# A change to a kernel

A Trainium2 kernel in raw Bass. Each change is traced through the code before it is run; then its result is given, and at the end why.

## The inputs

From the reference program:

~~~python
D_MODEL = 1024
BATCH = 1
SEQ = 512
DEPTH = 1
MEM_LEN = 256
D_MIX = D_MODEL
SSD_DIM = D_MIX // 2
SSD_HEAD_DIM = 64
SSD_HEADS = SSD_DIM // SSD_HEAD_DIM
SSD_GROUPS = 2
SSD_STATE = 64
CONV_K = 4
CHUNK = 128
SB_DIM = D_MIX - SSD_DIM
SB_HEAD_DIM = 64
SB_HEADS = SB_DIM // SB_HEAD_DIM
Q_BLOCK = 128
XA_HEADS = 4
XA_HEAD_DIM = 128
XA_DIM = XA_HEADS * XA_HEAD_DIM
D_FF = 4 * D_MODEL
EPS = 1e-5
GN = SSD_GROUPS * SSD_STATE
CONV_DIM = SSD_DIM + 2 * GN
IN_DIM = SSD_DIM + CONV_DIM + SSD_HEADS + 3 * SB_DIM
DEPTH_2 = 2
CHUNK_2 = 64
N_META = 16
N_MIXERS = 2
EPS_2 = 1e-6
GLA_HEADS = 4
GLA_KEY = D_MODEL // 2
GLA_DK = GLA_KEY // GLA_HEADS
GLA_DV = D_MODEL // GLA_HEADS
GLA_GATE_RANK = 16
GLA_TAU = 16.0
GLA_IN = 2 * GLA_KEY + 2 * D_MODEL
ATT_HEADS = 8
ATT_HEAD_DIM = D_MODEL // ATT_HEADS
KV_LATENT = 256
IDX_HEADS = 8
IDX_DIM = 64
TOPK_MAX = 256
DSA_IN = ATT_HEADS * ATT_HEAD_DIM + KV_LATENT + IDX_HEADS * IDX_DIM + IDX_DIM + IDX_HEADS
REL_BUCKETS = 32
def setup_inputs(seed=0):
    out = dict(first_inputs(seed))
    for name, value in second_inputs(seed + 1).items():
        if name != "x":
            out[name + "_2"] = value
    return out
def setup_inputs(seed=0):
    import zlib
    import numpy as np
    out = dict(_drawn_inputs(seed))
    spreads = {}
    factors = {'norm_xa_g': 8.0, 'norm_mem_g': 6.289, 'dsa_g_kv_2': 4.302}
    for name, (base, spread) in spreads.items():
        noise = np.random.default_rng([zlib.crc32(name.encode()), seed]).standard_normal(out[name].shape)
        drawn = base * np.exp(spread * noise) if base else spread * noise
        out[name] = __import__('jax').numpy.asarray(drawn.astype(out[name].dtype))
    for name, factor in factors.items():
        out[name] = (out[name] * factor).astype(out[name].dtype)
    return out
~~~

## The kernel

This version passes the check below. Parts that the changes do not touch are left out, as marked.

~~~python
from contextlib import ExitStack
import numpy as np
import concourse.bass as bass
from concourse import mybir
F32 = mybir.dt.float32
F32R = mybir.dt.float32r
ALU = mybir.AluOpType
ACT = mybir.ActivationFunctionType
AX = mybir.AxisListType
P = 128
D = 1024
KD = D // P
S1 = 512
META = 16
T2 = S1 + META
# ... lines 16 to 93 left out
def build(nc, weights, x_t, mem_t, meta_t, cols, consts, w_a2b, rel_t, rel_dram, w_sums, out):
# ... lines 95 to 97 left out
    with ctx:
# ... lines 99 to 103 left out
        def sem(name):
            if name not in sems:
                sems[name] = ctx.enter_context(nc.semaphore(name))
            return sems[name]
# ... lines 108 to 145 left out
        aux = pb("aux", [P, 4, 512])
# ... lines 147 to 200 left out
        p_t = sb("p_t", [P, 2, 4, S1], scope=after_v)
# ... lines 202 to 233 left out
        p_meta_t = sb("p_meta_t", [META, 2, S1], scope=c_parts)
# ... lines 235 to 239 left out
        seen_bias = sb("seen_bias", [P, 2, sum(META + P * n for n in range(1, 5))], scope=phase)
# ... lines 241 to 266 left out
        def h_tile(k, n):
            return wide(h, k, n) if n == T2 else one(h, k, META, T2)
# ... lines 269 to 417 left out
        def pe_linear(pe, L, hi, lo, first=0, ready=None, after=None, k_banks=1, between=None, first_unit=0,
                      deep=False):
            def unit(j, i):
# ... lines 421 to 425 left out
                if L.token_major:
                    width = UNIT // L.kc
                    starts = [0, META, META + P, META + 2 * P, META + 3 * P] if L.n == T2 else \
# ... lines 429 to 492 left out
        def act_evacuate(act, L, tile, after=None):
# ... lines 494 to 501 left out
        def act_splits(act, L, after=None):
# ... lines 503 to 516 left out
        def dve_evacuate(dve, L, tile, after=None):
# ... lines 518 to 594 left out
        def act_residual(act, L, N, after=None, splits_from=0):
# ... lines 596 to 661 left out
        def pool_final(pool):
# ... lines 663 to 672 left out
            for t in (KD - 2, KD - 1):
                nc.gpsimd.tensor_tensor(h[:, t, META:T2], h[:, t, META:T2], scale_d[:, 0:S1], ALU.mult)\
# ... lines 675 to 702 left out
        def dve_final(dve):
# ... lines 704 to 710 left out
            for t in range(0, KD - 2, 2):
                dve.wait_ge(sem("out_gained"), t + 2)
                nc.vector.tensor_tensor(h[:, t:t + 2, META:T2], h[:, t:t + 2, META:T2],
# ... lines 714 to 785 left out
        def dve_root(dve, N):
            n = N.n + N.first
            dve.wait_ge(sem("square_root"), N.roots0 + 1)
            if len(N.slots) == 2:
# ... lines 790 to 792 left out
                for metas in (scale_d[:, 0:META], scale_tok[:, 0, 0:1]):
# ... lines 794 to 819 left out
            def sem(self, what):
                return sem(f"norm_{what}")
# ... lines 822 to 886 left out
        def h1(k):
            return h[:, k, META:T2]
# ... lines 889 to 899 left out
        TOK = [(0, META)] + [(META + P * i, P) for i in range(4)]
        l_mix = LaterNorm(S1, EPS1, 0, tile_of(h, S1, META), gain_of("g_mix"), tile_of(x_hi, S1), tile_of(x_lo, S1),
# ... lines 902 to 909 left out
        l_xa = LaterNorm(S1, EPS1, 0, tile_of(h, S1, META), gain_of("g_xa"), *v_parts(S1))
        l_ff = LaterNorm(S1, EPS1, 0, tile_of(h, S1, META), gain_of("g_ff"), *v_parts(S1), quad=True)
        l_mix0 = LaterNorm(S1, EPS2, META, tile_of(h, S1, META), lambda k: g_fin_mix0[:, bass.ds(k, 1)],
                           *v_parts(S1, META), slots=(0, 1), square_scale=gain_of("g_fin"), tokens=TOK)
        l_ffn0 = LaterNorm(T2, EPS2, 0, tile_of(h, T2), gain_of("g_ffn0"), *v_parts(T2), quad=True)
        l_mix1 = LaterNorm(T2, EPS2, 0, tile_of(h, T2), gain_of("g_mix1"), *v_parts(T2), tokens=TOK)
        l_ffn1 = LaterNorm(S1, EPS2, 0, tile_of(h, S1, META), gain_of("g_ffn1"), *v_parts(S1), quad=True)
        l_fin = LaterNorm(S1, EPS2, 0, tile_of(h, S1, META), None, None, None)
# ... lines 918 to 1210 left out
        def pool_mixed_add(pool, t):
            pool.wait_ge(sem("fill_taken"), WA_FILL + t + 1)
            nc.gpsimd.tensor_tensor(h[:, t, META:T2], h[:, t, META:T2], tmp[:, 2 + t % 2, 0:S1], ALU.add)\
# ... lines 1214 to 1455 left out
        def cross_logits(hd, t, n=1):
# ... lines 1457 to 1576 left out
        def dve_cross(dve):
# ... lines 1578 to 1590 left out
            def normalized(hd):
                dve.wait_ge(sem("xa_exp"), hd + 1)
                link(dve, nc.vector.reciprocal(x_stat[:, hd, 0, :], x_stat[:, hd, 2, :]))
                nc.vector.tensor_tensor(xp[:, hd % 2, :, :], xp[:, hd % 2, :, :],
                                        spread(x_stat[:, hd, 0, :], [P, 4, MEM]), ALU.mult).then_inc(sem("xa_p"), 1)
# ... lines 1596 to 1605 left out
            normalized(0)
# ... lines 1607 to 1609 left out
            normalized(1)
            taken(3)
            normalized(2)
# ... lines 1613 to 1615 left out
            normalized(3)
# ... lines 1617 to 1714 left out
        def act_relu2(act, L, after=None):
# ... lines 1716 to 1760 left out
        def dve_relu2(dve, L, after=None):
# ... lines 1762 to 1834 left out
        GCHUNK = [(0, 0, META)] + [(1 + c // 2, 64 * (c % 2), 64) for c in range(8)]
# ... lines 1836 to 1885 left out
        def dve_gla_projections(dve):
            def first_block_out():
                link(dve, nc.vector.reciprocal(rstd[:, META:T2], rstd[:, META:T2]))
                for t in range(KD):
                    ins = nc.vector.scalar_tensor_tensor(h[:, t, META:T2], h[:, t, META:T2], param("g_fin", t),
                                                         rstd[:, META:T2], ALU.mult, ALU.mult)
# ... lines 1892 to 1940 left out
        GSPLIT = META + 2 * P
# ... lines 1942 to 2098 left out
        def act_swiglu(act, L, after=None):
# ... lines 2100 to 2135 left out
        def dve_swiglu(dve, L, after=None):
# ... lines 2137 to 2243 left out
        KEYS = [META + P * n for n in range(5)]
        BLOCK = [(0, META)] + [(META + P * i, P) for i in range(4)]
# ... lines 2246 to 2338 left out
        def pool_latent_lo(pool):
            for c in range(2):
                pool.wait_ge(sem("c_hi"), c + 1)
                nc.gpsimd.tensor_tensor(c_lo[:, c, :], c_t[:, c, :], c_hi[:, c, :].bitcast(F32), ALU.subtract)\
                    .then_inc(sem("c_lo"), 1)
        def act_keys_values(act):
            act_evacuate(act, DK, lambda j, i, m, s: nc.scalar.activation(
                half(k_all[:, m, :]), psum_tile(s, T2), ACT.Copy))
            nc.scalar.preload_act_table(ACT.Exp)
            act_evacuate(act, DV, lambda j, i, m, s: nc.scalar.activation(
                v_all[0:TOK[m][1], m, :].rearrange("p (x n) -> p x n", x=2), lin[s][0:TOK[m][1], :, :], ACT.Copy),
                after={(0, 4): lambda: [act_exp(act, 0, n) for n in (1, 2)]})
        HEADS = 8
        SEEN_AT = [0] + [sum(KEYS[1:n]) for n in TILES]
        def logits_in(n):
            return (None, lin[0][:, 0, 0:KEYS[1]], lin[0][:, 0, KEYS[1]:KEYS[1] + KEYS[2]],
                    lin[0][:, 1, 0:KEYS[3]], lin[1][:, :, 0:HALF])[n]
        def first_logits_in(n):
            return (None, aux[:, 0, 0:KEYS[1]], aux[:, 0, KEYS[1]:KEYS[1] + KEYS[2]],
                    aux[:, 1, 0:KEYS[3]])[n]
        def seen(hd, n):
            return seen_bias[:, hd % 2, SEEN_AT[n]:SEEN_AT[n] + KEYS[n]]
        def pool_bias_load(pool, hd):
            shifted = bass.AP(tensor=rel_dram.tensor, offset=hd * P * VEC + P - 1, ap=[[VEC - 1, P], [1, T2]])
            pool.dma_start(rel_bias[:, hd % 2, :], shifted).then_inc(sem(f"bias_loaded{hd % 2}"), 16)
        def pool_bias_first(pool):
            pool.wait_ge(sem("rel_kept"), 16)
            pool_bias_load(pool, 0)
            pool_bias_load(pool, 1)
        def seen_sum(eng, hd, n):
            at = REL0 - BLOCK[n][0]
            return eng.tensor_tensor(seen(hd, n), rel_bias[:, hd % 2, at:at + KEYS[n]], scores_of(n), ALU.add)
        def pool_attend(pool):
            pool.wait_ge(sem("at_logits_read"), 3)
            for hd in range(1, HEADS):
                pool.wait_ge(sem(f"bias_loaded{hd % 2}"), 16 * (hd // 2 + 1))
                for n in TILES:
                    if hd == 1:
                        pool.wait_ge(sem("masks_ready"), n)
                    else:
                        pool.wait_ge(sem("at_logits_read"), 4 * (hd - 1) + n - 2)
                    seen_sum(nc.gpsimd, hd, n).then_inc(sem("seen_ready"), 1)
                if hd == 1:
                    pool.wait_ge(sem("at_logits_read"), 4)
                    pool_bias_load(pool, 2)
                if hd + 2 < HEADS:
                    pool.wait_ge(sem("seen_ready"), 4 * hd)
                    pool_bias_load(pool, hd + 2)
        def pe_first_logits(pe):
            slot, before, _ = AQ.tile(0, 0, 0)
            pe.wait_ge(sem(f"lin_taken{slot}"), before + 1)
            slot, before, _ = DK.tile(0, 0, 0)
            pe.wait_ge(sem(f"lin_taken{slot}"), before + 1)
            for n in (1, 2, 3):
                mm = nc.tensor.matmul(first_logits_in(n), aq_t[:, 0, queries(n)], k_all[:, 0, 0:KEYS[n]],
                                      start=True, stop=True)
                if n > 1:
                    mm.then_inc(sem("at_logits"), 2 if n == 2 else 1)
        def pe_attend(pe):
            def logits(hd, tiles):
                if hd:
                    pe.wait_ge(sem("at_logits_read"), 4 * (hd - 1) + tiles[-1])
                for n in tiles:
                    for x, (a, b) in enumerate(((0, HALF), (HALF, T2)) if n == 4 else ((0, KEYS[n]),)):
                        o = logits_in(n)[:, x, :] if n == 4 else logits_in(n)
                        mm = nc.tensor.matmul(o, aq_t[:, hd, queries(n)], k_all[:, hd, a:b], start=True, stop=True)
                mm.then_inc(sem("at_logits"), len(tiles))
            def turned(hd, n):
                m = 4 * hd + n - 1
                pe.wait_ge(sem("at_p"), m + 1)
                if m >= 2:
                    pe.wait_ge(sem("at_pt"), m - 1)
                if hd and n == 1:
                    pe.wait_ge(sem("at_meta_pt"), hd)
                for b in range(n + 1):
                    k0, kn = BLOCK[b]
                    o = aux[0:kn, 3, queries(n)] if b == 0 else aux[:, 1 + n % 2, queries(b)]
                    mm = nc.tensor.transpose(o, tmp[:, n - 1, k0:k0 + kn], const("ident"))
                mm.then_inc(sem("at_turned"), 1)
            def mix(hd, blocks):
# ... lines 2419 to 2424 stand in the diff
                    if b == 0:
                        nc.tensor.matmul(aux[:, 0, :], v_all[0:META, 0, d], p_meta_t[:, hd % 2, :],
                                         start=True, stop=False)
                        continue
                    q0 = (b - 1) * P
                    mm = nc.tensor.matmul(aux[:, 0, q0:S1], v_all[:, b, d], p_t[:, hd % 2, b - 1, q0:S1],
                                          start=False, stop=(b == 4))
                if blocks[-1] == 4:
                    mm.then_inc(sem("at_o"), 1)
            pe.wait_ge(sem("lin_taken1"), DV.tiles_end // 2)
            logits(0, (4,))
            for hd in range(HEADS):
                more = hd + 1 < HEADS
                turned(hd, 1)
                if hd == 0:
                    wait_taken(pe, DV)
                if more:
                    logits(hd + 1, (1, 2))
                if hd == 0:
                    pe.wait_ge(sem("at_logits_read"), 3)
                turned(hd, 2)
                if hd:
                    mix(hd - 1, (0, 1))
                turned(hd, 3)
                if more:
                    logits(hd + 1, (3,))
                if hd:
                    mix(hd - 1, (2, 3, 4))
                turned(hd, 4)
                if more:
                    logits(hd + 1, (4,))
            mix(HEADS - 1, (0, 1, 2, 3, 4))
        def act_exp(act, hd, n):
            act.wait_ge(sem("at_max"), 4 * hd + n)
            t, st = tmp[:, n - 1, 0:KEYS[n]], at_stat[:, n - 1, :]
            nc.scalar.activation(t, t, ACT.Exp, bias=st[:, 1:2], accum_out=st[:, 2:3])\
                .then_inc(sem("at_exp"), 1)
        def act_attend(act):
            def exp(hd, n):
                act_exp(act, hd, n)
            def turned(hd, n):
# ... lines 2466 to 2478 stand in the diff
            exp(0, 3)
            exp(0, 4)
            for hd in range(HEADS):
                more = hd + 1 < HEADS
                turned(hd, 1)
                turned(hd, 2)
                if more:
                    exp(hd + 1, 1)
                turned(hd, 3)
                if more:
                    exp(hd + 1, 2)
                if hd:
                    output(hd - 1)
                turned(hd, 4)
                if more:
                    exp(hd + 1, 3)
                    exp(hd + 1, 4)
            output(HEADS - 1)
        def dve_attend(dve):
            def biased(hd, n):
                m = 4 * hd + n - 1
                t, st = tmp[:, n - 1, 0:KEYS[n]], at_stat[:, n - 1, :]
                dve.wait_ge(sem("at_logits"), m + 1)
                if hd:
                    dve.wait_ge(sem("seen_ready"), m - 3)
                    dve.wait_ge(sem("at_turned"), m - 3)
                nc.vector.scalar_tensor_tensor(as_bank(t, n), (logits_in if hd or n == 4 else first_logits_in)(n),
                                               scale_tok[:, 2, n:n + 1],
                                               as_bank(seen(hd, n), n), ALU.mult, ALU.add)\
                    .then_inc(sem("at_logits_read"), 1)
                dve.wait_ge(sem("at_logits_read"), m + 1)
                nc.vector.tensor_reduce(st[:, 1:2], t, AX.X, ALU.max, negate=True).then_inc(sem("at_max"), 1)
            def normalized(hd, n):
                m = 4 * hd + n - 1
                t, st = tmp[:, n - 1, 0:KEYS[n]], at_stat[:, n - 1, :]
                dve.wait_ge(sem("at_exp"), m + 1)
                link(dve, nc.vector.reciprocal(st[:, 3:4], st[:, 2:3]))
                nc.vector.tensor_scalar(t, t, st[:, 3:4], None, ALU.mult).then_inc(sem("at_p"), 1)
            def output_lo(hd):
                dve.wait_ge(sem("at_hi"), hd + 1)
                nc.vector.tensor_tensor(x_lo[:, hd, 0:S1], aux[:, 0, :], x_hi[:, hd, 0:S1].bitcast(F32), ALU.subtract)\
                    .then_inc(sem("at_lo"), 1)
            dve.wait_ge(sem("bias_loaded0"), 16)
            for n in TILES:
                if n == 4:
                    normalized(0, 1)
                    normalized(0, 2)
                dve_mask(dve, n)
                dve.wait_ge(sem("masks_ready"), n)
                link(dve, seen_sum(nc.vector, 0, n))
# ... lines 2529 to 2536 stand in the diff
                if more:
                    biased(hd + 1, 2)
                normalized(hd, 4)
# ... lines 2540 to 2545 stand in the diff
                    biased(hd + 1, 4)
            output_lo(HEADS - 1)
        def act_dsa_projections(act):
            next_hi(act, KW, 0, 0)
            act_root(act, l_mix1)
            slot, before, n = KW.tile(0, 0, 0)
            act.wait_ge(sem("lin_done"), n + 1)
            nc.scalar.activation(half(wi_row[:, :]), lin[slot][64:72, :, 0:HALF], ACT.Copy, scale=W_IDX_SCALE)\
                .then_inc(sem("wi_row"), 1)
            act.wait_ge(sem(f"lin_taken{slot}"), before + 1)
            nc.scalar.activation(ki_hi[:, :], ki_t[:, :], ACT.Copy).then_inc(sem("ki_hi"), 1)
            for u in range(2):
                next_hi(act, QI, u, 0)
                for m in range(2):
                    t = 2 * u + m
                    slot, _, n = QI.tile(u, m, 0)
                    act.wait_ge(sem("lin_done"), n + 1)
                    nc.scalar.activation(qi_parts[0:64, 2 * t, :], lin[slot][0:64, 0, :], ACT.Copy)
                    nc.scalar.activation(qi_parts[64:128, 2 * t + 1, :], lin[slot][64:128, 0, :], ACT.Copy)\
                        .then_inc(sem("qi_hi"), 1)
        def dve_dsa_projections(dve):
            next_lo(dve, KW, 0, 0)
            dve_root(dve, l_mix1)
            slot, _, n = KW.tile(0, 0, 0)
            dve.wait_ge(sem("lin_done"), n + 1)
            dve.wait_ge(sem("wi_row"), 1)
            for r in (0, 64):
                ins = nc.vector.tensor_tensor(half(ki_t[r:r + 64, :]), lin[slot][0:64, :, 0:HALF],
                                              half(scale_d[0:64, :]), ALU.mult)
            ins.then_inc(sem(f"lin_taken{slot}"), 1)
            dve.wait_ge(sem("ki_hi"), 1)
            nc.vector.tensor_tensor(ki_lo[:, :], ki_t[:, :], ki_hi[:, :].bitcast(F32), ALU.subtract)\
                .then_inc(sem("ki_lo"), 1)
            def qi_lo(j, i, m, slot):
                t = 2 * (2 * i + j) + m
                dve.wait_ge(sem("qi_hi"), t + 1)
                nc.vector.tensor_tensor(qi_parts[64:128, 2 * t, :], lin[slot][0:64, 0, :],
                                        qi_parts[0:64, 2 * t, :].bitcast(F32), ALU.subtract)
                return nc.vector.tensor_tensor(qi_parts[0:64, 2 * t + 1, :], lin[slot][64:128, 0, :],
                                               qi_parts[64:128, 2 * t + 1, :].bitcast(F32), ALU.subtract)
            dve_evacuate(dve, QI, qi_lo)
        def dve_latent(dve, m):
            slot, _, n = C_.tile(0, m, 0)
            dve.wait_ge(sem("lin_done"), n + 1)
            nc.vector.tensor_tensor(half(c_t[:, m, :]), psum_tile(slot, T2), half(scale_d[:, :]), ALU.mult)\
                .then_inc(sem(f"lin_taken{slot}"), 1)
        def pool_stick(pool):
            def clear(N, sums_before):
                pool.wait_ge(sem("square_sums"), sums_before)
                nc.gpsimd.memset(squares[:, N.slots[0], :], 0.0).then_inc(sem("square_added"), 2)
            def add_square(N, t):
                pool.wait_ge(sem("square_added"), N.added0 + t)
                pool.wait_ge(sem("square"), N.squares0 + t + 1)
                acc = squares[:, N.slots[0], 0:N.n]
                nc.gpsimd.tensor_tensor(acc, acc, tmp[:, t % 2, 0:N.n], ALU.add).then_inc(sem("square_added"), 1)
            pool.wait_ge(sem("qk_scaled"), 4)
            pool.dma_start(rel_dram[:, 0:1, :], rel_vec.unsqueeze(1)).then_inc(sem("rel_row"), 16)
            pool.wait_ge(sem("square_added"), l_mem.added0 + l_mem.k)
            pool_sb_other(pool, 0)
            pool.wait_ge(sem("rel_row"), 16)
            pool.dma_start(rel_dram[:, 1:P, :], rel_dram[:, 0:1, :].broadcast_to([8, P - 1, VEC]))\
                .then_inc(sem("rel_kept"), 16)
            pool_sb_other(pool, 1)
            clear(l_ssd, l_mix.idx + 1)
            pool.wait_ge(sem("square_added"), l_ssd.added0)
            pool_sb_other(pool, 2)
            add_square(l_ssd, 0)
            add_square(l_ssd, 1)
            pool.wait_ge(sem("square_added"), l_ssd.added0 + 2)
            pool_sb_other(pool, 3)
            add_square(l_ssd, 2)
            add_square(l_ssd, 3)
            clear(l_sb, l_mem.idx + 1)
            pool.wait_ge(sem("square_added"), l_sb.added0)
            pool_sb_other(pool, 4)
            pool_sb_other(pool, 5)
            pool_sb_other(pool, 6)
            pool_mixed_add(pool, 0)
            add_square(l_sb, 0)
            pool_mixed_add(pool, 1)
# ... lines 2626 to 2642 left out
        def meta_tile(slot):
            return tmp[:, slot, 0:KD * META].rearrange("p (k t) -> p k t", k=KD)
        block = ctx.enter_context(nc.Block())
        @block.sync
        def _(sp):
            sp.dma_start(w_raw[:, 0, :], weights[0]).then_inc(sem("w_loaded0"), 16)
            for t in range(0, KD, 2):
                sp.dma_start(h[:, t:t + 2, META:T2], x_t[:, t:t + 2, :]).then_inc(sem(f"x_loaded{t}"), 16)
            sp.dma_start(cst[:, :, :], consts).then_inc(sem("consts_loaded"), 16)
            sp.dma_start(w_raw[:, 1, :], weights[1]).then_inc(sem("w_loaded1"), 16)
            sp.dma_start(h[:, :, 0:META], meta_t).then_inc(sem("meta_loaded"), 16)
            for unit in range(2, n_units):
                sp_unit(sp, unit)
            for t in range(0, KD, 2):
# ... lines 2657 to 2660 left out
                sp.dma_start(out[:, t:t + 2, :], h[:, t:t + 2, META:T2]).then_inc(sem("out_written"), 16)
            sp.wait_ge(sem("out_written"), 16 * KD // 2)
        @block.scalar
        def _(act):
# ... lines 2665 to 2683 left out
            nc.scalar.activation(v_hi[:, :, 0:META], meta_tile(2), ACT.Copy).then_inc(sem("meta_hi"), 1)
# ... lines 2685 to 2743 left out
        def _(dve):
# ... lines 2745 to 2770 left out
            metas = h[:, :, 0:META]
            nc.vector.tensor_tensor(meta_tile(2), metas, spread(gain_row("g_mix0"), [P, KD, META]), ALU.mult)\
# ... lines 2773 to 2775 left out
            nc.vector.tensor_reduce(squares[:, 1, 0:META], meta_tile(3).rearrange("p k t -> p t k"), AX.X, ALU.add)
            dve.wait_ge(sem("meta_hi"), 1)
            link(dve, nc.vector.tensor_tensor(v_lo[:, :, 0:META], meta_tile(2), v_hi[:, :, 0:META].bitcast(F32),
# ... lines 2779 to 2797 left out
        def _(pe):
# ... lines 2799 to 2814 left out
            pe_linear(pe, QI, v_hi, v_lo, first=META)
            pe_index_weights(pe)
            pe_linear(pe, C_, v_hi, v_lo, between=pe_index(pe))
            pe_linear(pe, AQ, v_hi, v_lo, first=META,
# ... lines 2819 to 2929 left out
~~~

## The check

Each version is built for the chip and then run in the instruction-level simulator with its race detector on. The run must end, and the outputs must be finite and agree with the reference within bounds. A version can fail by a data race, a semaphore race, a deadlock, NaN or inf, wrong values, a read of memory that it has not written, or a refusal by the build. The simulator fills memory that was never written with NaN and refuses most reads of bytes that still belong to an earlier tile. The race detector takes semaphore waits and drains, with what follows from them, as order. Queue order serves between TensorE's matmuls and transposes, except in the row-tile case below; on another engine it does not order a compute instruction's write after an earlier compute instruction's read, whatever the distance. It also counts as data races, when nothing orders them, two engines on one PSUM bank and 32-partition quadrant, reads included; two matmuls from different row tiles of one tiling mode into one bank and quadrant; and two Pool instructions in which different Q7 cores both read or both write the same 16 partitions, the cores being counted from each operand's start partition. A wait on an engine's compute instruction covers its earlier compute instructions. Most reads of SBUF or PSUM bytes last written under another tensor's name are refused, padding included.

## Change 1, to the kernel above

~~~diff
--- before.py
+++ after.py
@@ -2419,6 +2419,7 @@
                 d = slice(hd * P, hd * P + P)
                 if blocks[0] == 0:
                     pe.wait_ge(sem("at_meta_pt"), hd + 1)
+                    pe.wait_ge(sem("at_pt"), 4 * hd + 4)
                     if hd:
                         pe.wait_ge(sem("at_lo"), hd)
                 for b in blocks:
@@ -2466,13 +2467,12 @@
                 act.wait_ge(sem("at_turned"), 4 * hd + n)
                 if hd >= 2 and n == 1:
                     act.wait_ge(sem("at_o"), hd - 1)
+                if n == 4:
+                    nc.scalar.activation(p_meta_t[:, hd % 2, :], aux[0:META, 3, :], ACT.Copy)\
+                        .then_inc(sem("at_meta_pt"), 1)
                 nc.scalar.activation(p_t[:, hd % 2, 0:n, queries(n)],
                                      aux[:, 1 + n % 2, 0:n * P].rearrange("p (b q) -> p b q", b=n), ACT.Copy)\
                     .then_inc(sem("at_pt"), 1)
-                if n == 4:
-                    act.wait_ge(sem("at_pt"), 4 * hd + 4)
-                    nc.scalar.activation(p_meta_t[:, hd % 2, :], aux[0:META, 3, :], ACT.Copy)\
-                        .then_inc(sem("at_meta_pt"), 1)
             def output(hd):
                 act.wait_ge(sem("at_o"), hd + 1)
                 nc.scalar.activation(x_hi[:, hd, 0:S1], aux[:, 0, :], ACT.Copy).then_inc(sem("at_hi"), 1)
@@ -2529,8 +2529,6 @@
                 biased(0, n)
             for hd in range(HEADS):
                 more = hd + 1 < HEADS
-                if hd:
-                    normalized(hd, 2)
                 if more:
                     biased(hd + 1, 1)
                 normalized(hd, 3)
@@ -2540,6 +2538,7 @@
                 if more:
                     biased(hd + 1, 3)
                     normalized(hd + 1, 1)
+                    normalized(hd + 1, 2)
                 if hd:
                     output_lo(hd - 1)
                 if more:
~~~

### Trace

1. Hunks, in order.
 - PE `mix`: when `blocks[0] == 0`, adds `pe.wait_ge(sem("at_pt"), 4 * hd + 4)`.
 - ACT `turned`, n == 4: the `p_meta_t` copy from aux bank 3 moves ahead of the `p_t` copy from aux bank 1, and the ACT wait on `at_pt` goes.
 - DVE loop head: drops `if hd: normalized(hd, 2)`.
 - DVE loop tail: adds `normalized(hd + 1, 2)` after `normalized(hd + 1, 1)`, before `output_lo(hd - 1)` and `biased(hd + 1, 4)`. It touches tmp slot 1, at_stat row 1, `at_exp` and `at_p`.

2. Does `mix` still know that `p_t` is complete? Formerly `at_meta_pt` = hd+1 implied `at_pt` = 4hd+4 through the ACT wait. Now `at_meta_pt` = hd+1 no longer implies `at_pt` = 4hd+4, and the new PE wait supplies the second fact. For hd=0 it needs 4, for hd=3 16, for hd=7 32. ACT makes four `at_pt` increments per head, so 32 is the final total and each value is reached. `mix(hd, (2, 3, 4))` follows `mix(hd, (0, 1))` on the PE queue and inherits the wait.

3. Can the new wait block? `mix(hd-1, (0, 1))` comes after `turned(hd, 2)`, where m = 4hd+1 and the wait is already `at_pt >= m - 1` = 4hd. The added value is 4(hd-1)+4 = 4hd, the same. For the final `mix(7, ...)`, ACT `turned(7, 4)` precedes `output(7)`. Before it stands `output(6)`, needing `at_o` 7, which `mix(6, (2, 3, 4))` gives ahead of PE `turned(7, 4)`. It is reachable.

4. Is bank 3 or bank 1 rewritten too soon now that `at_meta_pt` fires before the `p_t` copy? PE `turned(hd+1, 1)` waits `at_meta_pt` hd+1 before writing bank 3, so the ACT read is finished. It also writes bank 1+1%2 = 2, last read by ACT for n=3; its wait is `at_pt` 4hd+3, exactly that copy. Bank 1, still being read for n=4, is next written by `turned(hd+1, 2)`, which waits `at_pt` 4hd+4. PSUM must be guarded by bank and quadrant, as the Trainium skill's PSUM page says, and both banks are.

5. Does ACT overwrite `p_meta_t` or `p_t` halves under a reader? For head 2 the half is 0, last read by `mix(0)`. `turned(2, 1)` waits `at_o` 1, raised on the last matmul of `mix(0)`, and the n=4 copies follow that wait. That `mix(0)` itself waited for `at_pt` 4 and `at_meta_pt` 1, so the older ACT writes to the same bytes are ordered too. The removed wait guarded nothing else printed.

6. Is every tile normalized once and in `at_p` order? The prologue does (0,1) and (0,2). Trip 0 does (0,3), (0,4), (1,1), (1,2); trip 1 does (1,3), (1,4), (2,1), (2,2); trip 6 ends with (7,1), (7,2); trip 7 does (7,3), (7,4). The count `m + 1` in PE `turned` keeps its meaning.

7. Deadlock through the earlier position? In trip 0, `normalized(1, 2)` waits `at_exp` 6, i.e. `exp(1, 2)`. ACT issues that after `turned(0, 3)`. This needs PE `turned(0, 3)`, which needs `at_p` 3: done earlier in the trip. `exp(1, 2)` needs `at_max` 6 from `biased(1, 2)`, also earlier.
 Trip 3: `exp(4, 2)` follows ACT `turned(3, 3)`. PE reaches its `turned(3, 3)` after `mix(2, (0, 1))`, which needs `at_lo` 2. That is `output_lo(1)`, issued in DVE trip 2. `output(2)` and `exp(4, 4)` come later on ACT, so neither the delayed `output_lo(2)` nor `biased(4, 4)` lies on the path.
 Trip 6: `exp(7, 2)` needs PE past `mix(5, (0, 1))`, `at_lo` 5, from `output_lo(4)` in trip 5. No cycle appears.

8. Does the moved normalization race on slot 1? Its reciprocal overwrites `st[:, 3:4]`, read by the previous head's tensor_scalar. The chain is `at_exp` → `at_max` → `biased(hd+1, 2)`, which waited `at_turned` 4hd+2, which needed `at_p` 4hd+2: that read is complete. The in-place `t` is safe from the exp by `at_exp`, and the reciprocal feeds its consumer through `link`, needed because DVE's own queue does not make read-after-write safe. `biased(hd+1, 4)` touches slot 3 only.

9. Does the later `output_lo(hd - 1)` lose bank 0? `mix(hd)`, one PE trip later, still waits `at_lo` hd before opening with `start=True`. ACT's read precedes DVE's through `at_hi`.

10. Weighing: the riskiest access is `mix` reading `p_t` once `at_meta_pt` no longer covers the n=4 copy; the line `pe.wait_ge(sem("at_pt"), 4 * hd + 4)` closes it. The moved DVE wait has an acyclic path. No operand, shape or allocation changes. The forecast is a pass.

Verdict before the run: it passes the check (chance of passing: 95 in 100).

### Result

The version passed the check. It also gave the right result on a Trainium2 chip.

## Why change 1 passed

A near version failed with a data race:

~~~text
RaceCondition: Single-core race (core 0)
READ(p_t) without proper synchronization with prior op WRITE(p_t) which is Activation instruction #873, but this READ is only synchronized with Activation instructions through #872.
Prior Instruction I-2567 : ACT Activation out=[dt.float32@p_t_set+2432:[[4096, 128], [512, 4], [1, 128]]] in=[dt.float32@aux_set+512:[[2048, 128], [1, 512]], 0, 1, 0] func=ActivationFunctionType.Copy  update:S[at_pt]++1
[cut]
~~~

From that version to this one:

~~~diff
--- before.py
+++ after.py
@@ -2420,4 +2420,5 @@
                 if blocks[0] == 0:
                     pe.wait_ge(sem("at_meta_pt"), hd + 1)
+                    pe.wait_ge(sem("at_pt"), 4 * hd + 4)
                     if hd:
                         pe.wait_ge(sem("at_lo"), hd)
~~~

`p_t` could most easily break at its last tile. ACT now raises `at_meta_pt` before it issues the n = 4 copy into `p_t`, so `pe.wait_ge(sem("at_meta_pt"), hd + 1)` no longer covers that copy. The added `pe.wait_ge(sem("at_pt"), 4 * hd + 4)` does.

The near version lacks only that line. Its message names an ACT write with four blocks from `aux_set+512` (bank 1, so n = 4) at `p_t_set+2432`. That offset is 2048 + 384: an odd head, last query block. The read was synchronized only through #872, likely the `p_meta_t` copy just before #873. The message does not print the reader.

The reader is likely `mix(HEADS - 1, (0, 1, 2, 3, 4))`. For heads 0 to 6, `mix(hd - 1, ...)` follows PE `turned(hd, 2)`, whose `pe.wait_ge(sem("at_pt"), m - 1)` is already 4hd, enough for head hd-1. The final mix follows `turned(7, 4)`, where m - 1 is 30. Without the new line 31 and 32 are uncovered; `at_meta_pt` 8 follows increment 31 in ACT order, leaving 32.

The rule comes from the task's check and the message: a wait on an engine's compute instruction covers its earlier compute instructions, not later ones. The earlier kernel was protected because the n = 4 `p_t` copy stood ahead of the meta copy in ACT order, so PE's wait on `at_meta_pt` covered it; `act.wait_ge(sem("at_pt"), 4 * hd + 4)` between the two made the same order explicit.

The trace in hindsight. Step 2 decided it: `at_meta_pt` no longer implies `at_pt`, and the PE wait restores the order. Step 3 computed that the added value equals 4hd, already waited for in `turned(hd, 2)`, but did not draw the consequence that the line matters only for the final `mix(7, ...)`, where the earlier wait stops at 30. The pass settles the doubt about deadlock in step 7 for the simulator, and the chip result was right as well. Step 8 leans on `link`, whose body is left out.

To carry over. When a change moves a semaphore increment ahead of another write that the consumer reads, check which wait then covers that write, and test the last loop trip separately, since a later trip's wait may hide the gap elsewhere.
